# A change to a kernel

A Trainium2 kernel in Tile for eight cores. Each change is traced through the code before it is run; then its result is given, and at the end why.

## The inputs

From the reference program:

~~~python
D_MODEL = 1024
BATCH = 1
SEQ = 1024
DEPTH = 1
GRID_W = 64
CTX_LEN = 256
D_POOL = 1024
POOL_GROUPS = 4
POOL_WINDOWS = (2, 4, 8, 16)
POOL_GW = D_POOL // POOL_GROUPS
D_LRU = 1024
LRU_BLOCKS = 8
LRU_BW = D_LRU // LRU_BLOCKS
LRU_CONV_W = 4
LRU_C = 8.0
D_FF = 3 * D_MODEL
FFN_CONV_W = 3
N_MOD = 6
EPS = 1e-6
D_IN = D_POOL + 2 * D_LRU + 2 * D_MODEL
SPLITS = (D_POOL, D_POOL + D_LRU, D_POOL + 2 * D_LRU, D_POOL + 2 * D_LRU + D_MODEL)
kernel_name = 'hybrid_pool_rglru_convffn_dit_block'
_drawn_inputs = setup_float32
def setup_float32(seed: int = 0) -> dict:
    key = jax.random.key(0)
    ks = jax.random.split(key, 32)
    f32 = jnp.float32
    def nrm(k, shape, scale):
        return jax.random.normal(k, shape, f32) * scale
    p_lam = jax.random.uniform(ks[19], (DEPTH, 2, D_LRU), f32, 0.9, 0.999)
    return {
        'x': nrm(ks[0], (BATCH, SEQ, D_MODEL), 1.0),
        'c': nrm(ks[1], (BATCH, D_MODEL), 1.0),
        'ctx': nrm(ks[2], (BATCH, CTX_LEN, D_MODEL), 1.0),
        'c_ctx': nrm(ks[3], (D_MODEL,), 1.0),
        'w_mod': nrm(ks[4], (DEPTH, D_MODEL, N_MOD * D_MODEL), D_MODEL ** -0.5),
        'b_mod': nrm(ks[5], (DEPTH, N_MOD * D_MODEL), 0.01),
        'g_pre_mix': 1.0 + nrm(ks[6], (DEPTH, D_MODEL), 0.05),
        'g_post_mix': 1.0 + nrm(ks[7], (DEPTH, D_MODEL), 0.05),
        'g_pre_ffn': 1.0 + nrm(ks[8], (DEPTH, D_MODEL), 0.05),
        'g_post_ffn': 1.0 + nrm(ks[9], (DEPTH, D_MODEL), 0.05),
        'w_in': nrm(ks[10], (DEPTH, D_MODEL, D_IN), D_MODEL ** -0.5),
        'pool_w': nrm(ks[11], (DEPTH, POOL_GROUPS, POOL_GW, POOL_GW), POOL_GW ** -0.5),
        'pool_scale': 1.0 + nrm(ks[12], (DEPTH, D_POOL), 0.1),
        'lru_conv_w': nrm(ks[13], (DEPTH, LRU_CONV_W, D_LRU), LRU_CONV_W ** -0.5),
        'lru_conv_b': nrm(ks[14], (DEPTH, D_LRU), 0.01),
        'lru_wa': nrm(ks[15], (DEPTH, 2, LRU_BLOCKS, LRU_BW, LRU_BW), LRU_BW ** -0.5),
        'lru_ba': nrm(ks[16], (DEPTH, 2, D_LRU), 0.01),
        'lru_wx': nrm(ks[17], (DEPTH, 2, LRU_BLOCKS, LRU_BW, LRU_BW), LRU_BW ** -0.5),
        'lru_bx': nrm(ks[18], (DEPTH, 2, D_LRU), 0.01),
        'lru_lambda': jnp.log(p_lam) - jnp.log1p(-p_lam),
        'w_proj_pool': nrm(ks[20], (DEPTH, D_POOL, D_MODEL), D_POOL ** -0.5),
        'w_proj_lru': nrm(ks[21], (DEPTH, D_LRU, D_MODEL), D_LRU ** -0.5),
        'w_out': nrm(ks[22], (DEPTH, D_MODEL, D_MODEL), D_MODEL ** -0.5),
        'w_up': nrm(ks[23], (DEPTH, D_MODEL, 2 * D_FF), D_MODEL ** -0.5),
        'ffn_conv_w': nrm(ks[24], (DEPTH, FFN_CONV_W, FFN_CONV_W, 1, D_FF), 1.0 / FFN_CONV_W),
        'ffn_conv_b': nrm(ks[25], (DEPTH, D_FF), 0.01),
        'w_down': nrm(ks[26], (DEPTH, D_FF, D_MODEL), D_FF ** -0.5),
    }
def setup_float32(seed=0):
    import zlib
    import numpy as np
    out = dict(_drawn_inputs(seed))
    spreads = {}
    factors = {'ctx': 22.851,
     'b_mod': 3.164,
     'lru_conv_b': 6.088,
     'lru_ba': 64.0,
     'lru_bx': 39.628,
     'ffn_conv_b': 8.0}
    for name, (base, spread) in spreads.items():
        noise = np.random.default_rng([zlib.crc32(name.encode()), seed]).standard_normal(out[name].shape)
        drawn = base * np.exp(spread * noise) if base else spread * noise
        out[name] = __import__('jax').numpy.asarray(drawn.astype(out[name].dtype))
    for name, factor in factors.items():
        out[name] = (out[name] * factor).astype(out[name].dtype)
    return out
def setup_inputs():
    return {k: jnp.asarray(v).astype(jnp.bfloat16) for k, v in setup_float32(0).items()}
~~~

## The kernel

This version passes the check below. Parts that the changes do not touch are left out, as marked.

~~~python
import numpy as np
import ml_dtypes
import concourse.bass as bass
from concourse import mybir
from concourse.replica_groups import logical_to_physical_core_id, get_dma_mask_from_physical, CoreAddress
BF = mybir.dt.bfloat16
F32 = mybir.dt.float32
AF = mybir.ActivationFunctionType
OP = mybir.AluOpType
ET = mybir.EngineType
GROUPS = [list(range(8))]
ALL = ("core_a", "core_b", "hbm")
def input_shard_spec():
    return {
        "x": (None, ALL, None),
        "ctx": (None, ALL, None),
        "lru_conv_w": (None, None, ALL),
        "lru_conv_b": (None, ALL),
        "lru_wa": (None, None, ALL, None, None),
        "lru_wx": (None, None, ALL, None, None),
        "lru_ba": (None, None, ALL),
        "lru_bx": (None, None, ALL),
# ... lines 23 to 26 left out
def pool_factors():
    facs = []
    for w in (2, 4, 8, 16):
        def one(n):
            pos = np.arange(n)
            lo = np.clip(pos - w // 2, 0, n)
            hi = np.clip(pos + w - w // 2, 0, n)
            j = np.arange(n)
            m = ((j[None] >= lo[:, None]) & (j[None] < hi[:, None])).astype(np.float64)
            return m / (hi - lo)[:, None]
        r, c = one(16), one(64)
        p = np.arange(128)
        rr = np.stack([r[:, 2 * t + p // 64].T for t in range(8)], axis=1)
        cc = c[:, p % 64].T
        facs.append(np.concatenate([rr.reshape(128, 128), cc], axis=1))
    return np.stack(facs).astype(np.float32)
class Arena:
    def __init__(self, pool):
        self.pool, self.taken = pool, []
    def __call__(self, name, shape, dtype, first, last):
        size = int(np.prod(shape[1:])) * (4 if dtype == F32 else 2)
        size = (size + 31) // 32 * 32
        at = 0
        live = sorted((o, o + s) for o, s, f, l in self.taken if not (l < first or f > last))
        for lo, hi in live:
            if at + size <= lo:
                break
            at = max(at, hi)
        self.taken.append((at, size, first, last))
        return self.pool.tile(shape, dtype, name=name, offset=at)
    def top(self):
        return max(o + s for o, s, _, _ in self.taken)
def kernel(tc, ins, outs):
    nc = tc.nc
    out = outs[0]
    eye = np.eye(128)
    ident_d = nc.inline_tensor(np.stack([eye, -eye]).astype(ml_dtypes.bfloat16), name="ident_c")
    fac_d = nc.inline_tensor(pool_factors(), name="poolfac_c")
    with tc.sbuf_pool(name="small", bufs=1) as sm, tc.sbuf_pool(name="arena", bufs=1) as big, \
            tc.psum_pool(name="psum", bufs=1) as pp, \
            tc.manual_schedule():
        A = Arena(big)
        uid = [0]
        def P(bank, dtype=F32, banks=1):
            uid[0] += 1
            n = banks * (512 if dtype == F32 else 1024)
            return pp.tile([128, n], dtype, name=f"ps{uid[0]}", offset=bank * 2048)
        def small(name, shape, dtype=F32):
            return sm.tile(shape, dtype, name=name)
        def after(inst, on):
            tc.add_manual_dep(inst.ins, on.ins.name, mybir.DependencyInfo(mybir.DependencyClass.Sync, mybir.DependencyReason.DATA),
                              reason="keep the DMA queues free for the exchange")
            return inst
        zeros = small("zeros", [128, 512], BF)
        nc.vector.memset(zeros[:], 0.0)
        crow = small("crow", [16, 128], BF)
        xown = small("xown", [128, 1024], BF)
        cown = small("cown", [32, 1024], BF)
        ident2 = small("ident2", [128, 2, 128], BF)
        ident, nident = ident2[:, 0, :], ident2[:, 1, :]
        nc.sync.dma_start(out=crow[0:8, :], in_=ins["c"][0].rearrange("(k p) -> k p", p=128))
        nc.sync.dma_start(out=crow[8:16, :], in_=ins["c_ctx"][:].rearrange("(k p) -> k p", p=128))
        nc.sync.dma_start(out=xown[:], in_=ins["x"][0])
        nc.sync.dma_start(out=cown[:], in_=ins["ctx"][0])
        nc.sync.dma_start(out=ident2[:], in_=ident_d[:, :, :].rearrange("a p c -> p a c"))
        pid = nc.sync.partition_id()
        wmod1 = A("wmod1", [128, 8, 256], BF, 0, 0)
        w_mod_v = ins["w_mod"][0].rearrange("(k p) c -> p k c", p=128)
        nc.sync.dma_start(out=wmod1[:], in_=w_mod_v[:, :, bass.ds(pid * 256, 256)])
        st_a = small("st_a", [21, 128], BF)
        st_b = small("st_b", [66, 128], BF)
        rows = {}
        nrow = {0: 0, 1: 0}
        def vrow(eng, which, key, ap, n):
            at = nrow[which]
            rows[key] = (which, at)
            eng.dma_start(out=(st_a, st_b)[which][at:at + n, :], in_=ap)
            nrow[which] += n
# ... lines 105 to 108 left out
        vrow(nc.gpsimd, 0, "conv_b", ins["lru_conv_b"][:, :], 1)
        vrow(nc.gpsimd, 0, "ba", ins["lru_ba"][0], 2)
        vrow(nc.gpsimd, 0, "bx", ins["lru_bx"][0], 2)
        win = [A(f"win{b}", [128, 8, 128], BF, 0, 2) for b in range(3)]
        wing = A("wing", [128, 8, 256], BF, 0, 2)
        w_in_v = ins["w_in"][0].rearrange("(k p) c -> p k c", p=128)
        def load_win(b):
            return nc.sync.dma_start(out=win[b][:], in_=w_in_v[:, :, bass.ds(pid * 128 + b * 1024, 128)])
        fac = small("fac", [128, 192])
        nc.sync.dma_start(out=fac[:], in_=fac_d[bass.ds(pid // 2, 1), :, :].rearrange("g p f -> (g p) f"))
        load_win(1)
        wa = small("wa", [128, 2, 128], BF)
        wx = small("wx", [128, 2, 128], BF)
        nc.sync.dma_start(out=wa[:], in_=ins["lru_wa"][0].rearrange("s o c d -> c (s o) d"))
        nc.sync.dma_start(out=wx[:], in_=ins["lru_wx"][0].rearrange("s o c d -> c (s o) d"))
        eps = small("eps", [128, 1])
        nc.vector.memset(eps[:], 1e-6)
        dummy = small("dummy", [128, 1])
        nc.scalar.activation(dummy[:], eps[:], AF.Tanh)
        def warm(n, bank):
            p = P(bank)
            for _ in range(n):
                nc.tensor.matmul(p[:], lhsT=zeros[:, 0:128], rhs=zeros[:], start=True, stop=True)
        warm(11, 7)
        vca = small("vca", [128, 21])
        vcb = small("vcb", [128, 66])
        def col(key, i=0, n=1):
            which, o = rows[key]
            return (vca, vcb)[which][:, o + i:o + i + n]
        ssq = small("ssq", [128, 2])
        junk = small("junk", [128, 1024], BF)
        junka = small("junka", [128, 1024], BF)
        rstd = small("rstd", [128, 2])
        sendh = [A(f"sendh{i}", [128, 2, 160], BF, 0, 2) for i in range(4)]
        cth = small("cth", [16, 128])
        nc.scalar.activation(cth[:], crow[:], AF.Tanh, scale=0.5)
        csil = small("csil", [16, 128])
        csr = small("csr", [16, 128], BF)
        csb = small("csb", [128, 2, 8], BF)
        nc.vector.scalar_tensor_tensor(csil[:], cth[:], 1.0, crow[:], OP.add, OP.mult)
        nc.vector.tensor_scalar(csr[:], csil[:], 0.5, None, OP.mult)
        nc.scalar.activation(dummy[:], eps[:], AF.Sqrt)
        pcs = P(0, BF)
        nc.tensor.transpose(pcs[:, 0:16], csr[:], ident[0:16, 0:16])
        nc.scalar.copy(csb[:].rearrange("p a k -> p (a k)"), pcs[:, 0:16])
        nc.vector.scalar_tensor_tensor(junk[:], xown[:], 1.0, xown[:], OP.mult, OP.mult, accum_out=ssq[:, 0:1])
        sqc = small("sqc", [32, 2])
        nc.scalar.activation(junka[0:32, 0:512], cown[:, 0:512], AF.Square, accum_out=sqc[:, 0:1])
        nc.scalar.activation(rstd[:, 0:1], ssq[:, 0:1], AF.Sqrt, scale=1.0 / 1024, bias=eps[:])
        nc.scalar.activation(junka[0:32, 512:1024], cown[:, 512:1024], AF.Square, accum_out=sqc[:, 1:2])
        nc.vector.scalar_tensor_tensor(sqc[:, 0:1], sqc[:, 0:1], 1.0 / 1024, eps[0:32, :], OP.mult, OP.add)
        nc.scalar.activation(rstd[0:32, 1:2], sqc[:, 1:2], AF.Sqrt, scale=1.0 / 1024, bias=sqc[:, 0:1])
        dgx = small("dgx", [128, 128], BF)
        dgc = small("dgc", [32, 32], BF)
        nc.vector.reciprocal(rstd[:, 0:1], rstd[:, 0:1])
        nc.vector.tensor_scalar(dgx[:], ident, rstd[:, 0:1], None, OP.mult)
        ptv = [P(3 + i)[:, 0:320].rearrange("p (k t) -> p k t", k=2) for i in range(4)]
        pva = P(1, BF)
        nc.tensor.transpose(pva[:, 0:21], st_a[:], ident[0:21, 0:21])
        pm = P(2)
        for b in range(2):
            for k in range(8):
                nc.tensor.matmul(pm[:, 2 * b:2 * b + 2], lhsT=wmod1[:, k, b * 128:(b + 1) * 128], rhs=csb[:, :, k],
                                 start=k == 0, stop=k == 7)
        for k in range(8):
            nc.tensor.matmul(ptv[k // 2][:, k % 2, 0:128], lhsT=xown[:, k * 128:(k + 1) * 128], rhs=dgx[:], start=True, stop=True)
        nc.vector.tensor_copy(vca[:], pva[:, 0:21])
        nc.vector.reciprocal(rstd[0:32, 1:2], rstd[0:32, 1:2])
        nc.vector.tensor_scalar(dgc[:], ident2[0:32, 0, 0:32], rstd[0:32, 1:2], None, OP.mult)
        for k in range(8):
            nc.tensor.matmul(ptv[k // 2][:, k % 2, 128:160], lhsT=cown[:, k * 128:(k + 1) * 128], rhs=dgc[:], start=True, stop=True)
        warm(13, 7)
        modl1 = small("modl1", [128, 2, 2])
        nc.vector.tensor_tensor(modl1[:], pm[:, 0:4].rearrange("p (b j) -> p b j", j=2),
# ... lines 183 to 191 left out
        hA = [A(f"hA{i}", [128, 8, n, 160], BF, 0, 2) for i, (_, n) in enumerate(hK)]
        def hk(k):
            return hA[k // 2][:, :, k % 2, :]
        upc = A("upc", [128, 259], BF, 1, 2)
        upx = A("upx", [128, 1027], BF, 1, 2)
        pmat = A("pmat", [128, 8, 16, 64], BF, 0, 1)
        def make_pmat(eng, t):
            eng.tensor_tensor(pmat[:, t], fac[:, 128:192].unsqueeze(1).to_broadcast([128, 16, 64]),
                              fac[:, t * 16:(t + 1) * 16].unsqueeze(2).to_broadcast([128, 16, 64]), OP.mult)
        with tc.collective(replica_groups=GROUPS, shared_outs=[moda1[:]] + [h[:] for h in hA], sems=5) as cc:
            inc_m = cc.remote_dma_broadcast_einops(moda1[:], modl1[:].rearrange("p b j -> p (b j)"), remote_sem=cc.sems[4], repeat="R p f -> S p R f")
            for i, (k0, n) in enumerate(hK):
                inc = cc.remote_dma_broadcast_einops(hA[i][:].rearrange("p r k t -> p r (k t)"),
                                                     sendh[i][:].rearrange("p k t -> p (k t)"),
                                                     remote_sem=cc.sems[i], repeat="R p f -> S p R f")
            cc.wait_inc(cc.sems[4], inc_m, acquire=[moda1[:]])
            nc.gpsimd.memset(upc[:, 0:2], 0.0)
            nc.gpsimd.memset(upc[:, 258:259], 0.0)
            nc.gpsimd.memset(upx[:, 0:2], 0.0)
            nc.gpsimd.memset(upx[:, 1026:1027], 0.0)
            cc.wait_inc(cc.sems[0], inc, acquire=[hA[0][:]])
            make_pmat(nc.gpsimd, 6)
            for i in range(1, 4):
                cc.wait_inc(cc.sems[i], inc, acquire=[hA[i][:]])
        mod1 = moda1[:].rearrange("p r (b j) -> p (r b) j", j=2)
        lam = col("lam", 0, 2)
        nlam = small("nlam", [128, 2])
        nc.vector.tensor_scalar(nlam[:], lam, -1.0, None, OP.mult)
        alam = small("alam", [128, 2])
        nc.vector.tensor_tensor(alam[:], lam, nlam[:], OP.max)
# ... lines 222 to 226 left out
        hba = small("hba", [128, 4])
# ... lines 228 to 231 left out
        sc_x = small("sc_x", [128, 8])
# ... lines 233 to 236 left out
        held = nc.vector.tensor_copy(shb[:], mod1[:, 0:8, :])
        def bc(v):
            return v.unsqueeze(2).to_broadcast([128, 8, 128])
        w1x = A("w1x", [128, 8, 128], BF, 0, 2)
# ... lines 241 to 248 left out
        spl = small("spl", [128, 2])
        nc.vector.scalar_tensor_tensor(spl[:], nlam[:], 0.0, llam[:], OP.max, OP.add)
        cs = small("cs", [128, 2])
        nc.vector.tensor_scalar(cs[:], spl[:], -4.0, None, OP.mult)
        ncs = small("ncs", [128, 2])
        nc.vector.tensor_scalar(ncs[:], spl[:], 4.0, None, OP.mult)
        for t in range(4):
            make_pmat(nc.vector, t)
        after(load_win(0), held)
        nc.sync.dma_start(out=wing[:], in_=w_in_v[:, :, bass.ds(pid * 256 + 3072, 256)])
        load_win(2)
        vrow(nc.sync, 1, "b_mod2", ins["b_mod"][0, bass.ds(pid * 512 + 2048, 512)].rearrange("(k p) -> k p", p=128), 4)
        chain = []
        def paced(tile, src, n, lag=3):
            step = tile.shape[1] // n
            for q in range(n):
                d = nc.sync.dma_start(out=tile[:, q * step:(q + 1) * step], in_=src[:, q * step:(q + 1) * step])
                if len(chain) >= lag:
                    after(d, chain[-lag])
                chain.append(d)
# ... lines 269 to 272 left out
        for w, key in ((wpp, "w_proj_pool"), (wpl, "w_proj_lru")):
            paced(w, ins[key][0].rearrange("(k p) c -> p k c", p=128), 4)
        def hx(k, half):
            return hk(k)[:, half * 4:half * 4 + 4, 0:128]
        pu = [P(5), P(6), P(7)]
# ... lines 278 to 286 left out
        for p, o, n, src in ((pcv[2], 768, 512, lambda k: upx[:, 512 + k:1024 + k]), (pcv[1], 256, 512, lambda k: upx[:, k:k + 512]),
# ... lines 288 to 290 left out
            if o == 256:
                nc.scalar.activation(xc[:, o:o + n], p[:, :n], AF.Identity, bias=col("conv_b"))
            else:
                nc.vector.tensor_scalar(xc[:, o:o + n], p[:, :n], col("conv_b"), None, OP.add)
        nc.gpsimd.tensor_tensor(win[0][:], win[0][:], bc(sc_x[:]), OP.mult)
        nc.gpsimd.tensor_copy(xc[:, 1280:1536], xc[:, 0:256])
        pup = [P(7), P(6)]
        def u_pool(tt):
            t = tt % 4
            for k in range(8):
                nc.tensor.matmul(pup[tt // 4][:, t * 128:(t + 1) * 128], lhsT=hk(k)[:, tt, 0:128],
                                 rhs=win[0][:, k, :], start=k == 0, stop=k == 7)
        u_pool(0)
        u_pool(1)
        pb2 = P(5)
        for b in range(3):
            for k in range(8):
                lhsT = wing[:, k, b * 128:(b + 1) * 128] if b < 2 else win[2][:, k, :]
                nc.tensor.matmul(pb2[:, b:b + 1], lhsT=lhsT, rhs=shb[:, k, 0:1], start=k == 0, stop=k == 7)
        bg = small("bg", [128, 3])
        nc.vector.tensor_scalar(bg[:, 0:2], pb2[:, 0:2], 0.5, None, OP.mult)
        nc.vector.tensor_copy(bg[:, 2:3], pb2[:, 2:3])
        def gate(w, d, bank):
            p = P(bank, banks=3)
            if d == 0:
                parts = ((256, 0, 256), (512, 256, 512), (1024, 768, 512))
                view = p[:, 256:1536]
            else:
                parts = ((0, 256, 512), (512, 768, 512), (1024, 0, 256))
                view = p[:, 0:1280]
            for po, xo, n in parts:
                nc.tensor.matmul(p[:, po:po + n], lhsT=w[:, d, :], rhs=xc[:, xo:xo + n], start=True, stop=True)
            return view
        xcd = (xc[:, 0:1280], xc[:, 256:1536])
        a, T, a2, ti = [], [], [], []
        for d in range(2):
            a.append(A(f"a{d}", [128, 1280], F32, 1, 2))
            T.append(A(f"T{d}", [128, 1280], BF, 1, 2))
            a2.append(A(f"a2{d}", [128, 1280], BF, 1, 2))
            ti.append(A(f"ti{d}", [128, 1280], BF, 1, 2))
        tr = [A(f"tr{d}", [128, 1280], F32, 1, 2) for d in range(2)]
        up = A("up", [128, 8, 128], BF, 1, 1)
        for d in range(2):
            nc.scalar.activation(tr[d][:], gate(wa, d, 3 - 3 * d), AF.Tanh, scale=0.5, bias=hba[:, d:d + 1])
            nc.scalar.activation(a[d][:], tr[d][:], AF.Exp, scale=cs[:, d:d + 1], bias=cs[:, d:d + 1])
            if d == 0:
                u_pool(2)
                u_pool(3)
                nc.vector.tensor_copy(up[:, 0:4, :].rearrange("p t c -> p (t c)"), pup[0][:])
        for d in range(2):
            nc.scalar.activation(T[d][:], tr[d][:], AF.Tanh, scale=ncs[:, d:d + 1], bias=ncs[:, d:d + 1])
        nc.gpsimd.tensor_tensor(wing[:, :, 128:256], wing[:, :, 128:256], bc(sc_x[:]), OP.mult)
        for t in (4, 5, 7):
            make_pmat(nc.vector, t)
        for tt in range(4, 8):
            u_pool(tt)
        nc.vector.tensor_copy(up[:, 4:8, :].rearrange("p t c -> p (t c)"), pup[1][:])
        nc.vector.tensor_tensor(win[2][:], win[2][:], bc(sc_x[:]), OP.mult)
        for d in range(2):
            nc.scalar.activation(ti[d][:], gate(wx, d, 3 - 3 * d), AF.Tanh, scale=0.5, bias=hba[:, 2 + d:3 + d])
        for d in range(2):
            nc.gpsimd.tensor_tensor(a2[d][:], a[d][:], a[d][:], OP.mult)
        for key, n in (("pool_scale", 8), ("g_post_mix", 8), ("g_pre_ffn", 8), ("g_post_ffn", 8)):
            vrow(nc.gpsimd, 1, key, ins[key][0].rearrange("(k p) -> k p", p=128), n)
        vrow(nc.gpsimd, 1, "fcw", ins["ffn_conv_w"][0].rearrange("a b o (k p) -> (a b o k) p", p=128), 27)
        vrow(nc.gpsimd, 1, "fcb", ins["ffn_conv_b"][0].rearrange("(k p) -> k p", p=128), 3)
        nc.vector.tensor_tensor(wing[:, :, 0:128], wing[:, :, 0:128], bc(sc_x[:]), OP.mult)
        nc.vector.scalar_tensor_tensor(a2[0][:], a2[0][:], 1.0, T[0][:], OP.add, OP.mult)
        send0 = A("send0", [128, 8, 128], BF, 1, 2)
        for half in range(2):
            p = P(7 - half)
            for t in range(8):
                nc.tensor.matmul(p[:], lhsT=up[:, t, :], rhs=pmat[:, t, half * 8:half * 8 + 8, :], start=t == 0, stop=False)
            for t in range(4):
                nc.tensor.matmul(p[:, t * 128:(t + 1) * 128], lhsT=up[:, half * 4 + t, :], rhs=nident, start=False, stop=t == 3)
            nc.vector.tensor_copy(send0[:, half * 4:(half + 1) * 4, :], p[:].rearrange("p (s t) -> p s t", s=4))
            if half == 0:
                nc.vector.tensor_scalar(ti[0][:], ti[0][:], 1.0, None, OP.add)
                nc.vector.scalar_tensor_tensor(a2[1][:], a2[1][:], 1.0, T[1][:], OP.add, OP.mult)
        nc.vector.tensor_tensor(ti[0][:], ti[0][:], xcd[0], OP.mult)
        for d in range(2):
            nc.scalar.activation(T[d][:], a2[d][:], AF.Sqrt, scale=0.25)
        nc.scalar.activation(dummy[:], eps[:], AF.Gelu_apprx_tanh)
        nc.gpsimd.tensor_scalar(ti[1][:], ti[1][:], 1.0, 1.0, OP.add, OP.mult)
        nc.gpsimd.tensor_tensor(ti[1][:], ti[1][:], xcd[1], OP.mult)
        recv0 = A("recv0", [128, 8, 128], BF, 1, 3)
        def a2a(dst, src, f):
            with tc.collective(replica_groups=GROUPS, shared_outs=[dst[:]], sems=1) as cc:
                inc = cc.remote_dma_broadcast_einops(dst[:].rearrange(f), src, remote_sem=cc.sems[0], rearrange="R p S f -> S p R f")
                cc.wait_inc(cc.sems[0], inc, acquire=[dst[:]])
        a2a(recv0, send0[:], "p r t -> p r t")
        h = T
        nc.vector.tensor_tensor(ti[0][:], ti[0][:], T[0][:], OP.mult)
        nc.vector.tensor_tensor_scan(h[0][:], a[0][:], ti[0][:], 0.0, OP.mult, OP.add)
        nc.vector.tensor_tensor(ti[1][:], ti[1][:], T[1][:], OP.mult)
        nc.vector.tensor_tensor_scan(h[1][:, ::-1], a[1][:, ::-1], ti[1][:, ::-1], 0.0, OP.mult, OP.add)
        wmod2 = A("wmod2", [128, 8, 512], BF, 2, 3)
        paced(wmod2, w_mod_v[:, :, bass.ds(pid * 512 + 2048, 512)], 2)
        wout = A("wout", [128, 8, 1024], BF, 2, 3)
        w_out_v = ins["w_out"][0].rearrange("(k p) c -> p k c", p=128)
        paced(wout[:, 0:4], w_out_v[:, 0:4], 2)
        send1 = A("send1", [128, 8, 2, 128], BF, 1, 2)
        gl = A("gl", [128, 1024], BF, 1, 2)
        for b, bank in ((2, 3), (0, 0), (1, 6)):
            for half in range(2):
                p = P(bank + half)
                for k in range(8):
                    lhsT = wing[:, k, b * 128:(b + 1) * 128] if b < 2 else win[2][:, k, :]
                    nc.tensor.matmul(p[:], lhsT=lhsT, rhs=hx(k, half), start=k == 0, stop=k == 7)
                if b == 2:
                    nc.scalar.activation(gl[:, half * 512:(half + 1) * 512], p[:], AF.Gelu_apprx_tanh, bias=bg[:, 2:3])
                else:
                    sent = nc.scalar.activation(send1[:, half * 4:(half + 1) * 4, b, :], p[:].rearrange("p (s t) -> p s t", s=4), AF.Tanh,
                                         scale=0.5, bias=bg[:, b:b + 1])
        recv1 = A("recv1", [128, 8, 2, 128], BF, 1, 3)
        recv2 = A("recv2", [128, 8, 128], BF, 1, 3)
        moda2 = small("moda2", [128, 8, 4])
        modl2 = small("modl2", [128, 4])
        send2 = A("send2", [128, 1024], BF, 1, 2)
        nc.vector.tensor_tensor(send2[:], h[0][:, 256:1280], h[1][:, 0:1024], OP.add)
        nc.vector.tensor_tensor(send2[:], send2[:], gl[:], OP.mult)
        pvb = P(5, BF)
        nc.tensor.transpose(pvb[:, 0:66], st_b[:], ident[0:66, 0:66])
        nc.vector.tensor_copy(vcb[:], pvb[:, 0:66])
        pm2 = P(2)
        for b in range(4):
            for k in range(8):
                nc.tensor.matmul(pm2[:, b:b + 1], lhsT=wmod2[:, k, b * 128:(b + 1) * 128], rhs=csb[:, 0, k:k + 1],
                                 start=k == 0, stop=k == 7)
        nc.vector.tensor_tensor(modl2[:], pm2[:, 0:4], col("b_mod2", 0, 4), OP.add)
        with tc.collective(replica_groups=GROUPS, shared_outs=[recv1[:], recv2[:], moda2[:]], sems=3) as cc:
            inc2 = cc.remote_dma_broadcast_einops(recv2[:], send2[:].rearrange("p (s t) -> p s t", s=8), remote_sem=cc.sems[0],
                                                  rearrange="R p S f -> S p R f")
            inc1 = cc.remote_dma_broadcast_einops(recv1[:].rearrange("p r b t -> p r (b t)"), send1[:].rearrange("p s b t -> p s (b t)"),
                                                  remote_sem=cc.sems[1], rearrange="R p S f -> S p R f")
            incm = cc.remote_dma_broadcast_einops(moda2[:], modl2[:], remote_sem=cc.sems[2], repeat="R p f -> S p R f")
            cc.wait_inc(cc.sems[0], inc2, acquire=[recv2[:]])
            cc.wait_inc(cc.sems[1], inc1, acquire=[recv1[:]])
            cc.wait_inc(cc.sems[2], incm, acquire=[moda2[:]])
        for q in range(2):
            after(nc.sync.dma_start(out=wout[:, 4 + q * 2:6 + q * 2], in_=w_out_v[:, 4 + q * 2:6 + q * 2]), sent)
        wup = A("wup", [128, 8, 2, 384], BF, 3, 4)
        w_up_v = ins["w_up"][0].rearrange("(k p) c -> p k c", p=128)
        for hh in range(2):
            nc.sync.dma_start(out=wup[:, :, hh, :], in_=w_up_v[:, :, bass.ds(pid * 384 + hh * 3072, 384)])
        mod2 = moda2[:].rearrange("p r b -> p (r b)")
        ga1, sh2, sc2, ga2 = (mod2[:, i * 8:(i + 1) * 8] for i in range(4))
        ypT = A("ypT", [128, 8, 128], BF, 3, 3)
        for half in range(2):
            p = P(5 - half)
            for j4 in range(4):
                j = half * 4 + j4
                for i in range(2):
                    nc.tensor.matmul(p[:, j4 * 128:(j4 + 1) * 128], lhsT=pw[:, j // 2, i, (j % 2) * 128:(j % 2 + 1) * 128],
                                     rhs=recv0[:, 2 * (j // 2) + i, :], start=i == 0, stop=i == 1)
            nc.vector.tensor_tensor(ypT[:, half * 4:half * 4 + 4, :], p[:].rearrange("p (j t) -> p j t", j=4),
# ... lines 447 to 449 left out
        mT = [A(f"mT{h}", [128, 4, 128], BF, 3, 3) for h in range(2)]
        def project(w, src, gate0, dst, bank):
            for half in range(2):
                p = P(bank + half)
# ... lines 454 to 469 left out
        nc.vector.scalar_tensor_tensor(gp1[:], ga1, 0.5, col("g_post_mix", 0, 8), OP.mult, OP.mult)
        nc.vector.tensor_tensor(gp2[:], ga2, col("g_post_ffn", 0, 8), OP.mult)
        nc.vector.scalar_tensor_tensor(sc_f[:], sc2, 1.0, col("g_pre_ffn", 0, 8), OP.add, OP.mult)
        grow = [small(f"grow{gi}", [128, 1024], BF) for gi in range(2)]
        def gain_row(gi, bank):
            for half in range(2):
                p = P(bank + half)
                for k in range(4):
                    kk = half * 4 + k
                    nc.tensor.matmul(p[:, k * 128:(k + 1) * 128], lhsT=(gp1, gp2)[gi][:, kk:kk + 1].to_broadcast([128, 128]), rhs=ident, start=True, stop=True)
                nc.scalar.copy(grow[gi][:, half * 512:(half + 1) * 512], p[:])
        gain_row(0, 2)
        def part_rstd(parts, scale, name, beside=None):
            n = len(parts)
            sq = small(f"sq_{name}", [128, n])
# ... lines 485 to 505 left out
        def sum_xv(i):
            c = slice(*mixcols[i])
            nc.vector.scalar_tensor_tensor(junk[:, c], v[:, c], 2.0, xown[:, c], OP.mult, OP.mult, accum_out=sx_[:, i:i + 1])
# ... lines 509 to 550 left out
        with tc.collective(replica_groups=GROUPS, shared_outs=[t[:] for t in h2A], sems=4) as cc:
            for i in range(4):
                inc = cc.remote_dma_broadcast_einops(h2A[i][:].rearrange("p r k t -> p r (k t)"), h2T[i][:].rearrange("p k t -> p (k t)"),
                                                     remote_sem=cc.sems[i], repeat="R p f -> S p R f")
                cc.wait_inc(cc.sems[i], inc, acquire=[h2A[i][:]])
        sent = last
        x1 = A("x1", [128, 1024], F32, 3, 5)
# ... lines 558 to 564 left out
        PE_TAPS = ((1, 4, 7), (1, 4, 7), (1, 4, 7))
# ... lines 566 to 568 left out
                nc.gpsimd.tensor_scalar(fdiag[:, i, b, :], ident, col("fcw", t * 3 + b), 0.0, OP.mult, OP.add)
# ... lines 570 to 578 left out
        def h2x(k, half):
            i, j = kchunk[k]
            return h2A[i][:, half * 4:half * 4 + 4, j, :]
        def up_mm(b, hh, bank):
            p = [P(bank), P(bank + 1)]
            for k in range(8):
                for half in range(2):
                    nc.tensor.matmul(p[half][:], lhsT=wup[:, k, hh, b * 128:(b + 1) * 128], rhs=h2x(k, half), start=k == 0, stop=k == 7)
            return p
        def evac_g(b, p):
            for half in range(2):
                nc.scalar.copy(gp[b][:, 1 + half * 8:9 + half * 8, 1:65], p[half][:].rearrange("p (r c) -> p r c", r=8))
        def evac_u(b, p):
            for half in range(2):
                nc.scalar.copy(us[b][:, half * 512:(half + 1) * 512], p[half][:])
        def tap(b, t, lo=0, n=16):
            return gp[b][:, lo + t // 3:lo + t // 3 + n, t % 3:t % 3 + 64]
        def conv_pe(b, bank):
            p = [P(bank), P(bank + 1)]
            for half in range(2):
                for i, t in enumerate(PE_TAPS[b]):
                    nc.tensor.matmul(p[half][:], lhsT=fdiag[:, i, b, :], rhs=tap(b, t, half * 8, 8), start=i == 0, stop=i == len(PE_TAPS[b]) - 1)
            return p
        def conv_dve(b, p, mid=None):
            c = cv[b % 2]
            c3 = c[:].rearrange("p (r c) -> p r c", r=16)
# ... lines 605 to 617 left out
        def glu(b):
            nc.vector.tensor_tensor(ge[b][:], ge[b][:], us[b][:], OP.mult)
            a2a(gur[b], ge[b][:].rearrange("p (s t) -> p s t", s=8), "p r t -> p r t")
# ... lines 621 to 658 left out
        with tc.collective(replica_groups=GROUPS, shared_outs=[yall[:]], sems=4) as cc:
            for arm in tc.SwitchCoreId([ET.Pool], n=128):
# ... lines 661 to 667 left out
                if rank == 0:
                    for q in range(4):
                        cc.wait_inc(cc.sems[q], sum(bin(m).count("1") for m in masks), acquire=[yall[:, q]])
        for q in range(4):
            nc.sync.dma_start(out=out[0].rearrange("(r p) d -> p r d", p=128)[:, :, q * 256:(q + 1) * 256], in_=yall[:, q])
        print("arena bytes", A.top())
~~~

## The check

Each version is built for the chip and then run in the instruction-level simulator with its race detector on. The run must end, and the outputs must be finite and agree with the reference within bounds. A version can fail by a data race, a semaphore race, a deadlock, NaN or inf, wrong values, a read of memory that it has not written, or a refusal by the build. The simulator fills memory that was never written with NaN and refuses most reads of bytes that still belong to an earlier tile. Tile gives a tile its slot at its first write; tiles of one tag take their slots in the order in which the code first writes them, while other ready work may be reordered; a deadlock over slots is found when the kernel is built.

## Change 1, to the kernel above

~~~diff
--- before.py
+++ after.py
@@ -33,13 +33,9 @@
             hi = np.clip(pos + w - w // 2, 0, n)
             j = np.arange(n)
             m = ((j[None] >= lo[:, None]) & (j[None] < hi[:, None])).astype(np.float64)
-            return m / (hi - lo)[:, None]
-        r, c = one(16), one(64)
-        p = np.arange(128)
-        rr = np.stack([r[:, 2 * t + p // 64].T for t in range(8)], axis=1)
-        cc = c[:, p % 64].T
-        facs.append(np.concatenate([rr.reshape(128, 128), cc], axis=1))
-    return np.stack(facs).astype(np.float32)
+            return (m / (hi - lo)[:, None]).T
+        facs.append(np.concatenate([np.kron(one(16), np.eye(8)), np.kron(np.eye(2), one(64))], axis=1))
+    return np.stack(facs).astype(ml_dtypes.bfloat16)
 class Arena:
     def __init__(self, pool):
         self.pool, self.taken = pool, []
@@ -86,9 +82,9 @@
         ident, nident = ident2[:, 0, :], ident2[:, 1, :]
         nc.sync.dma_start(out=crow[0:8, :], in_=ins["c"][0].rearrange("(k p) -> k p", p=128))
         nc.sync.dma_start(out=crow[8:16, :], in_=ins["c_ctx"][:].rearrange("(k p) -> k p", p=128))
-        nc.sync.dma_start(out=xown[:], in_=ins["x"][0])
-        nc.sync.dma_start(out=cown[:], in_=ins["ctx"][0])
-        nc.sync.dma_start(out=ident2[:], in_=ident_d[:, :, :].rearrange("a p c -> p a c"))
+        nc.scalar.dma_start(out=xown[:], in_=ins["x"][0])
+        nc.scalar.dma_start(out=cown[:], in_=ins["ctx"][0])
+        nc.gpsimd.dma_start(out=ident2[:], in_=ident_d[:, :, :].rearrange("a p c -> p a c"))
         pid = nc.sync.partition_id()
         wmod1 = A("wmod1", [128, 8, 256], BF, 0, 0)
         w_mod_v = ins["w_mod"][0].rearrange("(k p) c -> p k c", p=128)
@@ -114,7 +110,7 @@
         w_in_v = ins["w_in"][0].rearrange("(k p) c -> p k c", p=128)
         def load_win(b):
             return nc.sync.dma_start(out=win[b][:], in_=w_in_v[:, :, bass.ds(pid * 128 + b * 1024, 128)])
-        fac = small("fac", [128, 192])
+        fac = small("fac", [128, 256], BF)
         nc.sync.dma_start(out=fac[:], in_=fac_d[bass.ds(pid // 2, 1), :, :].rearrange("g p f -> (g p) f"))
         load_win(1)
         wa = small("wa", [128, 2, 128], BF)
@@ -129,7 +125,7 @@
             p = P(bank)
             for _ in range(n):
                 nc.tensor.matmul(p[:], lhsT=zeros[:, 0:128], rhs=zeros[:], start=True, stop=True)
-        warm(11, 7)
+        warm(9, 7)
         vca = small("vca", [128, 21])
         vcb = small("vcb", [128, 66])
         def col(key, i=0, n=1):
@@ -145,24 +141,26 @@
         csil = small("csil", [16, 128])
         csr = small("csr", [16, 128], BF)
         csb = small("csb", [128, 2, 8], BF)
+        nc.scalar.activation(dummy[:], eps[:], AF.Sqrt)
+        nc.vector.scalar_tensor_tensor(junk[:], xown[:], 1.0, xown[:], OP.mult, OP.mult, accum_out=ssq[:, 0:1])
         nc.vector.scalar_tensor_tensor(csil[:], cth[:], 1.0, crow[:], OP.add, OP.mult)
         nc.vector.tensor_scalar(csr[:], csil[:], 0.5, None, OP.mult)
-        nc.scalar.activation(dummy[:], eps[:], AF.Sqrt)
         pcs = P(0, BF)
         nc.tensor.transpose(pcs[:, 0:16], csr[:], ident[0:16, 0:16])
-        nc.scalar.copy(csb[:].rearrange("p a k -> p (a k)"), pcs[:, 0:16])
-        nc.vector.scalar_tensor_tensor(junk[:], xown[:], 1.0, xown[:], OP.mult, OP.mult, accum_out=ssq[:, 0:1])
         sqc = small("sqc", [32, 2])
         nc.scalar.activation(junka[0:32, 0:512], cown[:, 0:512], AF.Square, accum_out=sqc[:, 0:1])
         nc.scalar.activation(rstd[:, 0:1], ssq[:, 0:1], AF.Sqrt, scale=1.0 / 1024, bias=eps[:])
         nc.scalar.activation(junka[0:32, 512:1024], cown[:, 512:1024], AF.Square, accum_out=sqc[:, 1:2])
+        nc.vector.reciprocal(rstd[:, 0:1], rstd[:, 0:1])
+        dgx = small("dgx", [128, 128], BF)
+        nc.vector.tensor_scalar(dgx[:], ident, rstd[:, 0:1], None, OP.mult)
+        nc.vector.tensor_copy(csb[:].rearrange("p a k -> p (a k)"), pcs[:, 0:16])
         nc.vector.scalar_tensor_tensor(sqc[:, 0:1], sqc[:, 0:1], 1.0 / 1024, eps[0:32, :], OP.mult, OP.add)
         nc.scalar.activation(rstd[0:32, 1:2], sqc[:, 1:2], AF.Sqrt, scale=1.0 / 1024, bias=sqc[:, 0:1])
-        dgx = small("dgx", [128, 128], BF)
         dgc = small("dgc", [32, 32], BF)
-        nc.vector.reciprocal(rstd[:, 0:1], rstd[:, 0:1])
-        nc.vector.tensor_scalar(dgx[:], ident, rstd[:, 0:1], None, OP.mult)
         ptv = [P(3 + i)[:, 0:320].rearrange("p (k t) -> p k t", k=2) for i in range(4)]
+        for k in range(8):
+            nc.tensor.matmul(ptv[k // 2][:, k % 2, 0:128], lhsT=xown[:, k * 128:(k + 1) * 128], rhs=dgx[:], start=True, stop=True)
         pva = P(1, BF)
         nc.tensor.transpose(pva[:, 0:21], st_a[:], ident[0:21, 0:21])
         pm = P(2)
@@ -170,8 +168,6 @@
             for k in range(8):
                 nc.tensor.matmul(pm[:, 2 * b:2 * b + 2], lhsT=wmod1[:, k, b * 128:(b + 1) * 128], rhs=csb[:, :, k],
                                  start=k == 0, stop=k == 7)
-        for k in range(8):
-            nc.tensor.matmul(ptv[k // 2][:, k % 2, 0:128], lhsT=xown[:, k * 128:(k + 1) * 128], rhs=dgx[:], start=True, stop=True)
         nc.vector.tensor_copy(vca[:], pva[:, 0:21])
         nc.vector.reciprocal(rstd[0:32, 1:2], rstd[0:32, 1:2])
         nc.vector.tensor_scalar(dgc[:], ident2[0:32, 0, 0:32], rstd[0:32, 1:2], None, OP.mult)
@@ -194,10 +190,6 @@
             return hA[k // 2][:, :, k % 2, :]
         upc = A("upc", [128, 259], BF, 1, 2)
         upx = A("upx", [128, 1027], BF, 1, 2)
-        pmat = A("pmat", [128, 8, 16, 64], BF, 0, 1)
-        def make_pmat(eng, t):
-            eng.tensor_tensor(pmat[:, t], fac[:, 128:192].unsqueeze(1).to_broadcast([128, 16, 64]),
-                              fac[:, t * 16:(t + 1) * 16].unsqueeze(2).to_broadcast([128, 16, 64]), OP.mult)
         with tc.collective(replica_groups=GROUPS, shared_outs=[moda1[:]] + [h[:] for h in hA], sems=5) as cc:
             inc_m = cc.remote_dma_broadcast_einops(moda1[:], modl1[:].rearrange("p b j -> p (b j)"), remote_sem=cc.sems[4], repeat="R p f -> S p R f")
             for i, (k0, n) in enumerate(hK):
@@ -210,7 +202,11 @@
             nc.gpsimd.memset(upx[:, 0:2], 0.0)
             nc.gpsimd.memset(upx[:, 1026:1027], 0.0)
             cc.wait_inc(cc.sems[0], inc, acquire=[hA[0][:]])
-            make_pmat(nc.gpsimd, 6)
+            vrow(nc.sync, 1, "b_mod2", ins["b_mod"][0, bass.ds(pid * 512 + 2048, 512)].rearrange("(k p) -> k p", p=128), 4)
+            for key, n in (("pool_scale", 8), ("g_post_mix", 8), ("g_pre_ffn", 8), ("g_post_ffn", 8)):
+                vrow(nc.gpsimd, 1, key, ins[key][0].rearrange("(k p) -> k p", p=128), n)
+            vrow(nc.gpsimd, 1, "fcw", ins["ffn_conv_w"][0].rearrange("a b o (k p) -> (a b o k) p", p=128), 27)
+            vrow(nc.gpsimd, 1, "fcb", ins["ffn_conv_b"][0].rearrange("(k p) -> k p", p=128), 3)
             for i in range(1, 4):
                 cc.wait_inc(cc.sems[i], inc, acquire=[hA[i][:]])
         mod1 = moda1[:].rearrange("p r (b j) -> p (r b) j", j=2)
@@ -252,12 +248,9 @@
         nc.vector.tensor_scalar(cs[:], spl[:], -4.0, None, OP.mult)
         ncs = small("ncs", [128, 2])
         nc.vector.tensor_scalar(ncs[:], spl[:], 4.0, None, OP.mult)
-        for t in range(4):
-            make_pmat(nc.vector, t)
         after(load_win(0), held)
         nc.sync.dma_start(out=wing[:], in_=w_in_v[:, :, bass.ds(pid * 256 + 3072, 256)])
         load_win(2)
-        vrow(nc.sync, 1, "b_mod2", ins["b_mod"][0, bass.ds(pid * 512 + 2048, 512)].rearrange("(k p) -> k p", p=128), 4)
         chain = []
         def paced(tile, src, n, lag=3):
             step = tile.shape[1] // n
@@ -295,10 +288,10 @@
         nc.gpsimd.tensor_tensor(win[0][:], win[0][:], bc(sc_x[:]), OP.mult)
         nc.gpsimd.tensor_copy(xc[:, 1280:1536], xc[:, 0:256])
         pup = [P(7), P(6)]
-        def u_pool(tt):
-            t = tt % 4
+        def u_pool(j):
             for k in range(8):
-                nc.tensor.matmul(pup[tt // 4][:, t * 128:(t + 1) * 128], lhsT=hk(k)[:, tt, 0:128],
+                tok = hk(k)[:, :, 0:128].rearrange("p r (a c) -> p r a c", a=2)[:, :, :, j * 8:(j + 1) * 8]
+                nc.tensor.matmul(pup[j // 4][:, (j % 4) * 128:(j % 4 + 1) * 128], lhsT=tok,
                                  rhs=win[0][:, k, :], start=k == 0, stop=k == 7)
         u_pool(0)
         u_pool(1)
@@ -329,55 +322,85 @@
             a2.append(A(f"a2{d}", [128, 1280], BF, 1, 2))
             ti.append(A(f"ti{d}", [128, 1280], BF, 1, 2))
         tr = [A(f"tr{d}", [128, 1280], F32, 1, 2) for d in range(2)]
-        up = A("up", [128, 8, 128], BF, 1, 1)
+        up = A("up", [128, 8, 128], BF, 1, 2)
+        vt = A("vt", [128, 1024], BF, 1, 2)
+        vk = A("vk", [128, 8, 128], BF, 1, 2)
+        send0 = A("send0", [128, 8, 128], BF, 1, 2)
+        send1 = A("send1", [128, 8, 2, 128], BF, 1, 2)
+        gl = A("gl", [128, 1024], BF, 1, 2)
+        def up_out(h):
+            nc.vector.tensor_copy(up[:, h * 4:h * 4 + 4, :].rearrange("p t c -> p (t c)"), pup[h][:])
+        def row_mean(h):
+            p = P(7 - h)
+            for j in range(4):
+                nc.tensor.matmul(p[:, j * 128:(j + 1) * 128], lhsT=up[:, h * 4 + j, :], rhs=fac[:, 0:128], start=True, stop=True)
+            nc.vector.tensor_copy(vt[:].rearrange("p (r j c) -> p j r c", r=16, j=8)[:, h * 4:h * 4 + 4],
+                                  p[:].rearrange("p (j r c) -> p j r c", j=4, r=16))
+        def to_tokens(h):
+            p = P(7 - h, BF)
+            for t in range(4):
+                nc.tensor.transpose(p[:, t * 128:(t + 1) * 128], vt[:, (h * 4 + t) * 128:(h * 4 + t + 1) * 128], ident)
+            nc.vector.tensor_copy(vk[:, h * 4:h * 4 + 4, :].rearrange("p t c -> p (t c)"), p[:, 0:512])
+        def col_mean(h):
+            p = P(7 - h)
+            for t in range(4):
+                nc.tensor.matmul(p[:, t * 128:(t + 1) * 128], lhsT=vk[:, h * 4 + t, :], rhs=fac[:, 128:256], start=True, stop=False)
+            for j in range(8):
+                nc.tensor.matmul(p[:].rearrange("p (r c) -> p r c", r=8)[:, :, j * 8:(j + 1) * 8], lhsT=up[:, j, :],
+                                 rhs=nident[:, h * 64:(h + 1) * 64], start=False, stop=j == 7)
+            nc.vector.tensor_copy(send0[:, h * 4:(h + 1) * 4, :], p[:].rearrange("p (s t) -> p s t", s=4))
+        def gate_mm(b, half, bank):
+            p = P(bank)
+            for k in range(8):
+                lhsT = wing[:, k, b * 128:(b + 1) * 128] if b < 2 else win[2][:, k, :]
+                nc.tensor.matmul(p[:], lhsT=lhsT, rhs=hx(k, half), start=k == 0, stop=k == 7)
+            return p
         for d in range(2):
             nc.scalar.activation(tr[d][:], gate(wa, d, 3 - 3 * d), AF.Tanh, scale=0.5, bias=hba[:, d:d + 1])
             nc.scalar.activation(a[d][:], tr[d][:], AF.Exp, scale=cs[:, d:d + 1], bias=cs[:, d:d + 1])
             if d == 0:
                 u_pool(2)
                 u_pool(3)
-                nc.vector.tensor_copy(up[:, 0:4, :].rearrange("p t c -> p (t c)"), pup[0][:])
+                up_out(0)
+        for j in range(4, 8):
+            u_pool(j)
+        nc.vector.tensor_tensor(win[2][:], win[2][:], bc(sc_x[:]), OP.mult)
+        nc.gpsimd.tensor_tensor(wing[:, :, 128:256], wing[:, :, 128:256], bc(sc_x[:]), OP.mult)
+        for d in range(2):
+            p = gate(wx, d, 3 - 3 * d)
+            nc.scalar.activation(ti[d][:], p, AF.Tanh, scale=0.5, bias=hba[:, 2 + d:3 + d])
+            if d == 0:
+                row_mean(0)
+                up_out(1)
+            else:
+                row_mean(1)
         for d in range(2):
             nc.scalar.activation(T[d][:], tr[d][:], AF.Tanh, scale=ncs[:, d:d + 1], bias=ncs[:, d:d + 1])
-        nc.gpsimd.tensor_tensor(wing[:, :, 128:256], wing[:, :, 128:256], bc(sc_x[:]), OP.mult)
-        for t in (4, 5, 7):
-            make_pmat(nc.vector, t)
-        for tt in range(4, 8):
-            u_pool(tt)
-        nc.vector.tensor_copy(up[:, 4:8, :].rearrange("p t c -> p (t c)"), pup[1][:])
-        nc.vector.tensor_tensor(win[2][:], win[2][:], bc(sc_x[:]), OP.mult)
-        for d in range(2):
-            nc.scalar.activation(ti[d][:], gate(wx, d, 3 - 3 * d), AF.Tanh, scale=0.5, bias=hba[:, 2 + d:3 + d])
         for d in range(2):
             nc.gpsimd.tensor_tensor(a2[d][:], a[d][:], a[d][:], OP.mult)
-        for key, n in (("pool_scale", 8), ("g_post_mix", 8), ("g_pre_ffn", 8), ("g_post_ffn", 8)):
-            vrow(nc.gpsimd, 1, key, ins[key][0].rearrange("(k p) -> k p", p=128), n)
-        vrow(nc.gpsimd, 1, "fcw", ins["ffn_conv_w"][0].rearrange("a b o (k p) -> (a b o k) p", p=128), 27)
-        vrow(nc.gpsimd, 1, "fcb", ins["ffn_conv_b"][0].rearrange("(k p) -> k p", p=128), 3)
+        nc.vector.tensor_scalar(ti[0][:], ti[0][:], 1.0, None, OP.add)
+        pg = {}
+        pg[2, 0] = gate_mm(2, 0, 3)
+        to_tokens(0)
         nc.vector.tensor_tensor(wing[:, :, 0:128], wing[:, :, 0:128], bc(sc_x[:]), OP.mult)
+        pg[2, 1] = gate_mm(2, 1, 4)
+        to_tokens(1)
         nc.vector.scalar_tensor_tensor(a2[0][:], a2[0][:], 1.0, T[0][:], OP.add, OP.mult)
-        send0 = A("send0", [128, 8, 128], BF, 1, 2)
-        for half in range(2):
-            p = P(7 - half)
-            for t in range(8):
-                nc.tensor.matmul(p[:], lhsT=up[:, t, :], rhs=pmat[:, t, half * 8:half * 8 + 8, :], start=t == 0, stop=False)
-            for t in range(4):
-                nc.tensor.matmul(p[:, t * 128:(t + 1) * 128], lhsT=up[:, half * 4 + t, :], rhs=nident, start=False, stop=t == 3)
-            nc.vector.tensor_copy(send0[:, half * 4:(half + 1) * 4, :], p[:].rearrange("p (s t) -> p s t", s=4))
-            if half == 0:
-                nc.vector.tensor_scalar(ti[0][:], ti[0][:], 1.0, None, OP.add)
-                nc.vector.scalar_tensor_tensor(a2[1][:], a2[1][:], 1.0, T[1][:], OP.add, OP.mult)
+        pg[0, 0] = gate_mm(0, 0, 0)
+        col_mean(0)
+        col_mean(1)
+        nc.vector.scalar_tensor_tensor(a2[1][:], a2[1][:], 1.0, T[1][:], OP.add, OP.mult)
         nc.vector.tensor_tensor(ti[0][:], ti[0][:], xcd[0], OP.mult)
         for d in range(2):
             nc.scalar.activation(T[d][:], a2[d][:], AF.Sqrt, scale=0.25)
         nc.scalar.activation(dummy[:], eps[:], AF.Gelu_apprx_tanh)
-        nc.gpsimd.tensor_scalar(ti[1][:], ti[1][:], 1.0, 1.0, OP.add, OP.mult)
-        nc.gpsimd.tensor_tensor(ti[1][:], ti[1][:], xcd[1], OP.mult)
         recv0 = A("recv0", [128, 8, 128], BF, 1, 3)
         def a2a(dst, src, f):
             with tc.collective(replica_groups=GROUPS, shared_outs=[dst[:]], sems=1) as cc:
                 inc = cc.remote_dma_broadcast_einops(dst[:].rearrange(f), src, remote_sem=cc.sems[0], rearrange="R p S f -> S p R f")
                 cc.wait_inc(cc.sems[0], inc, acquire=[dst[:]])
+        nc.gpsimd.tensor_scalar(ti[1][:], ti[1][:], 1.0, 1.0, OP.add, OP.mult)
+        nc.gpsimd.tensor_tensor(ti[1][:], ti[1][:], xcd[1], OP.mult)
         a2a(recv0, send0[:], "p r t -> p r t")
         h = T
         nc.vector.tensor_tensor(ti[0][:], ti[0][:], T[0][:], OP.mult)
@@ -389,19 +412,13 @@
         wout = A("wout", [128, 8, 1024], BF, 2, 3)
         w_out_v = ins["w_out"][0].rearrange("(k p) c -> p k c", p=128)
         paced(wout[:, 0:4], w_out_v[:, 0:4], 2)
-        send1 = A("send1", [128, 8, 2, 128], BF, 1, 2)
-        gl = A("gl", [128, 1024], BF, 1, 2)
-        for b, bank in ((2, 3), (0, 0), (1, 6)):
-            for half in range(2):
-                p = P(bank + half)
-                for k in range(8):
-                    lhsT = wing[:, k, b * 128:(b + 1) * 128] if b < 2 else win[2][:, k, :]
-                    nc.tensor.matmul(p[:], lhsT=lhsT, rhs=hx(k, half), start=k == 0, stop=k == 7)
-                if b == 2:
-                    nc.scalar.activation(gl[:, half * 512:(half + 1) * 512], p[:], AF.Gelu_apprx_tanh, bias=bg[:, 2:3])
-                else:
-                    sent = nc.scalar.activation(send1[:, half * 4:(half + 1) * 4, b, :], p[:].rearrange("p (s t) -> p s t", s=4), AF.Tanh,
-                                         scale=0.5, bias=bg[:, b:b + 1])
+        for b, half, bank in ((2, 0, 0), (2, 1, 0), (0, 0, 0), (0, 1, 1), (1, 0, 2), (1, 1, 5)):
+            p = pg[b, half] if (b, half) in pg else gate_mm(b, half, bank)
+            if b == 2:
+                nc.scalar.activation(gl[:, half * 512:(half + 1) * 512], p[:], AF.Gelu_apprx_tanh, bias=bg[:, 2:3])
+            else:
+                sent = nc.scalar.activation(send1[:, half * 4:(half + 1) * 4, b, :], p[:].rearrange("p (s t) -> p s t", s=4), AF.Tanh,
+                                            scale=0.5, bias=bg[:, b:b + 1])
         recv1 = A("recv1", [128, 8, 2, 128], BF, 1, 3)
         recv2 = A("recv2", [128, 8, 128], BF, 1, 3)
         moda2 = small("moda2", [128, 8, 4])
@@ -409,10 +426,10 @@
         send2 = A("send2", [128, 1024], BF, 1, 2)
         nc.vector.tensor_tensor(send2[:], h[0][:, 256:1280], h[1][:, 0:1024], OP.add)
         nc.vector.tensor_tensor(send2[:], send2[:], gl[:], OP.mult)
-        pvb = P(5, BF)
+        pvb = P(3, BF)
         nc.tensor.transpose(pvb[:, 0:66], st_b[:], ident[0:66, 0:66])
         nc.vector.tensor_copy(vcb[:], pvb[:, 0:66])
-        pm2 = P(2)
+        pm2 = P(4)
         for b in range(4):
             for k in range(8):
                 nc.tensor.matmul(pm2[:, b:b + 1], lhsT=wmod2[:, k, b * 128:(b + 1) * 128], rhs=csb[:, 0, k:k + 1],
@@ -437,7 +454,7 @@
         ga1, sh2, sc2, ga2 = (mod2[:, i * 8:(i + 1) * 8] for i in range(4))
         ypT = A("ypT", [128, 8, 128], BF, 3, 3)
         for half in range(2):
-            p = P(5 - half)
+            p = P(7 - half)
             for j4 in range(4):
                 j = half * 4 + j4
                 for i in range(2):
~~~

### Trace

1. Hunks, in order.
 - `pool_factors`: now two 128×128 matrices, `kron(one(16), eye(8))` and `kron(eye(2), one(64))`, in bf16.
 - Loads of `xown` and `cown` move to the ACT queue, and `ident2` to the Pool queue.
 - `fac` becomes [128,256] BF. The first warm-up drops from 11 to 9 matmuls.
 - Norm prologue: `dummy` Sqrt, the `ssq` pass and `dgx` move earlier. `csb` is copied by VectorE from `pcs` (bank 0). The `xown` matmuls (banks 3-6) move before `pva` (bank 1) and `pm` (bank 2).
 - `pmat` and `make_pmat` go. The `vrow` loads into `st_b` move into the first collective.
 - `u_pool(j)`: the stationary operand now gathers 16 rows × 8 columns of tokens; banks 7 and 6.
 - `up` now kept to phase 2, new `vt` and `vk`, early `send0`, `send1`, `gl`; new `row_mean`, `to_tokens`, `col_mean` on banks 7 and 6; `gate_mm` on banks 3, 4, 0, 1, 2, 5.
 - `pvb` moves to bank 3, `pm2` to bank 4, and the `ypT` matmuls to banks 7 and 6.

2. Factors. `one(n)` now returns `(m / ...).T`, so it is [input, output]. `kron(one(16), eye(8))` is indexed row*8+c on both sides; 16*8 = 128. `kron(eye(2), one(64))` is 128×128. The concatenation is [128,256], which matches `fac` and the DMA of one group `pid // 2`. Both sides are bf16, so the sync-queue DMA does not cast.

3. Prologue. Does `dgx` read `rstd[:, 0:1]` before its writer? `ssq` is written by the `junk` pass, ACT's Sqrt writes `rstd`, VectorE takes the reciprocal, then `dgx` follows. `ident` arrives by DMA into `ident2`, whose tracked dependency covers every reader. `csb` is written by `nc.vector.tensor_copy(... pcs[:, 0:16])` ahead of the `pm` matmuls in code order. A read of PSUM in bf16 by VectorE is legal. ACT waits on VectorE's `ssq`, and VectorE's wait on `sqc` comes after ACT can produce it, so no cycle forms.

4. `st_b` rows. The order is `b_mod2` 4, four keys of 8 each, `fcw` 27, `fcb` 3: 4+32+27+3 = 66. `b_mod2` still comes first on index 1. `b_mod2` uses `nc.sync`, where `pid` lives. `pvb` reads `st_b` much later. This place is in order.

5. `u_pool`. `hk(k)[:, :, 0:128]` is [128,8,128]; the split with a=2 gives c=64; the slice gives [128,8,2,8], 128 columns. Partition of the output is (2r+a)*8+c = row*8+c, which is the index that `fac[:, 0:128]` expects. For j=0 columns 0-7 of the grid, for j=7 columns 56-63. All ranks of `hA` are acquired before. `win[0]` is scaled by Pool before. Banks: j 0-3 in bank 7, j 4-7 in bank 6, each group closed before the next one's start in the bank, so the cleared bits hurt nothing there.

6. `row_mean(0)`. A new tile on bank 7 is written after `up_out(0)` read `pup[0]`. It uses `up` slots 0-3, written by that copy. Its four matmuls are each single, `start=True, stop=True`. Output columns (j, row, c) are copied into `vt` at row*64+j*8+c for j 0-3. `row_mean(1)` follows `up_out(1)` and fills j 4-7 through bank 6. So `vt` is complete before the first transpose.

7. `to_tokens(h)`. Transposes t=0..3 of `vt` columns (h*4+t)*128 write a bf16 PSUM tile, unit step, even counts; the copy takes 0:512 into `vk` slots h*4..h*4+3. No accumulation is involved, so bits cleared between transposes do not matter.

8. `gate_mm` banks. `gate(wx,0)` holds banks 3-5 and `gate(wx,1)` 0-2. `pg[2,0]` in bank 3 and `pg[2,1]` in 4 come after the read into `ti[0]`; `pg[0,0]` in bank 0 after the read into `ti[1]`. Later uses are 1, 2, 5, then `pvb` 3 and `pm2` 4 after the Gelu reads. `win[2]` is scaled after `pb2` read it raw and before `gate_mm(2, 0, 3)`; `wing[:, :, 0:128]` is scaled before `gate_mm(0, 0, 0)`. No bank is reused ahead of its reader.

9. `col_mean(0)`, tile P(7), one 2 KiB bank. First loop: `lhsT=vk[:, h * 4 + t, :], rhs=fac[:, 128:256], start=True, stop=False`. Do the four starts harm one another, given that something adds on later? The Trainium skill's PSUM page states that a first matmul of a group clears the written bits of the whole bank on the quadrants written, not only of its own columns, and that a later matmul without the flag overwrites where the bit is clear.
 - t=0: bits set on columns 0-127.
 - t=1: whole bank cleared, bits set on 128-255 only.
 - t=2: bits set on 256-383 only.
 - t=3: bits set on 384-511 only. The data in 0-383 stays, with bits clear.

10. Second loop: `p[:].rearrange("p (r c) -> p r c", r=8)[:, :, j * 8:(j + 1) * 8]`, `start=False`. j=0 writes columns r*64+0..7 for r 0-7. For r 0-5 (columns below 384) the bit is clear, so `-up` overwrites the column mean. For r 6 and 7 it adds. j=3 and j=7 touch other columns, 24-31 and 56-63 of each row, with the same split. Together the eight cover each column exactly once, so no later write repairs it.

11. Is there a line that closes this? The removed code had `start=t == 0` over the full 512 columns, so one start covered the bank and every later addition met a set bit. The new loop has a start in each of the four regions and leaves all four groups open. VectorE writes cannot set the bits, and no memset or other start intervenes. The matmuls run in order on TensorE, so this happens on every schedule.

12. Effect. `send0` holds, in 384 of 512 tokens per half, only -u in place of mean - u; the last 128 are right. `col_mean(1)` on bank 6 repeats it. For the width-2 group the mean over four tokens is about half of u in size, so the pool branch is altered plainly for 6 of 8 ranks' tokens. Everything stays finite: the old data is finite and fully written.

13. Remaining places. `nident[:, h*64:(h+1)*64]` picks partitions of rows h*8..h*8+7, as intended, and outputs 64 columns into 8×8. Is the write of 64 elements with a stepped output legal? The PSUM page speaks of a strided matmul output setting bits only where it addresses, so it is legal though slow. `send0` and `up` are declared for phases 1-2 and used there. The arena loses the 16 KiB `pmat` and gains `vt` and `vk`, 2 KiB each; growth is not a concern. `conv_dve`, `input_shard_spec`, `part_rstd` and `project` are partly unseen, but need not decide anything.

14. Weighing: order, banks, shapes and staging hold up. By the PSUM page's rule, the four starts in one bank before the subtraction lose the mean on three quarters of the tokens. The forecast is a run that ends with finite outputs that differ from the reference beyond the bounds.

Verdict before the run: it gives wrong values (chance of passing: 4 in 100).

### Result

The version was refused by the build.

~~~text
AssertionError: matmul: the stationary operand (lhsT) lowers to [[2560, 128], [320, 8], [64, 2], [1, 8]], which must be a [K, M] pattern with exactly one free dimension (got 4 dims including the partition dim); slice or rearrange lhsT so its free dims merge (the compiler back end: "RHS AP can only have one free dimension")
~~~

## Trying a fix

The build refuses the stationary operand of `u_pool`. `hk(k)` has rank step 2·160 = 320, so `tok` is eight ranks at 320, two rows at 64 and eight columns at 1. These three free dims cannot merge, and lhsT may have only one. The change's `tok` line set this off; step 5 counted only its 128 columns. The repair needs one free dim, such as one contiguous run. Rank `j`'s 128 tokens are one, and they are two whole grid rows, which suit `kron(eye(2), one(64))`. So the column mean goes first, its evacuation permutes `vt` to (j, row, c), and the row mean follows the transposes. This avoids a copy of all tokens. The fault of steps 9 to 11 sits in the same final sum; one full-bank zero start mends it.

~~~diff
--- before.py
+++ after.py
@@ -291,5 +291,5 @@
         def u_pool(j):
             for k in range(8):
-                tok = hk(k)[:, :, 0:128].rearrange("p r (a c) -> p r a c", a=2)[:, :, :, j * 8:(j + 1) * 8]
+                tok = hk(k)[:, j, 0:128]
                 nc.tensor.matmul(pup[j // 4][:, (j % 4) * 128:(j % 4 + 1) * 128], lhsT=tok,
                                  rhs=win[0][:, k, :], start=k == 0, stop=k == 7)
@@ -331,10 +331,10 @@
         def up_out(h):
             nc.vector.tensor_copy(up[:, h * 4:h * 4 + 4, :].rearrange("p t c -> p (t c)"), pup[h][:])
-        def row_mean(h):
+        def col_mean(h):
             p = P(7 - h)
-            for j in range(4):
-                nc.tensor.matmul(p[:, j * 128:(j + 1) * 128], lhsT=up[:, h * 4 + j, :], rhs=fac[:, 0:128], start=True, stop=True)
-            nc.vector.tensor_copy(vt[:].rearrange("p (r j c) -> p j r c", r=16, j=8)[:, h * 4:h * 4 + 4],
-                                  p[:].rearrange("p (j r c) -> p j r c", j=4, r=16))
+            for t in range(4):
+                nc.tensor.matmul(p[:, t * 128:(t + 1) * 128], lhsT=up[:, h * 4 + t, :], rhs=fac[:, 128:256], start=True, stop=True)
+            nc.vector.tensor_copy(vt[:].rearrange("p (j r c) -> p r j c", j=8, r=16)[:, h * 8:h * 8 + 8],
+                                  p[:].rearrange("p (r j c) -> p r j c", r=8, j=8))
         def to_tokens(h):
             p = P(7 - h, BF)
@@ -342,11 +342,12 @@
                 nc.tensor.transpose(p[:, t * 128:(t + 1) * 128], vt[:, (h * 4 + t) * 128:(h * 4 + t + 1) * 128], ident)
             nc.vector.tensor_copy(vk[:, h * 4:h * 4 + 4, :].rearrange("p t c -> p (t c)"), p[:, 0:512])
-        def col_mean(h):
+        def row_mean(h):
             p = P(7 - h)
+            nc.tensor.matmul(p[:], lhsT=zeros[:, 0:128], rhs=zeros[:], start=True, stop=False)
+            for j in range(8):
+                nc.tensor.matmul(p[:].rearrange("p (r c) -> p r c", r=8)[:, :, j * 8:(j + 1) * 8], lhsT=vk[:, j, :],
+                                 rhs=fac[:, h * 64:(h + 1) * 64].rearrange("p (r c) -> p r c", r=8), start=False, stop=False)
             for t in range(4):
-                nc.tensor.matmul(p[:, t * 128:(t + 1) * 128], lhsT=vk[:, h * 4 + t, :], rhs=fac[:, 128:256], start=True, stop=False)
-            for j in range(8):
-                nc.tensor.matmul(p[:].rearrange("p (r c) -> p r c", r=8)[:, :, j * 8:(j + 1) * 8], lhsT=up[:, j, :],
-                                 rhs=nident[:, h * 64:(h + 1) * 64], start=False, stop=j == 7)
+                nc.tensor.matmul(p[:, t * 128:(t + 1) * 128], lhsT=up[:, h * 4 + t, :], rhs=nident, start=False, stop=t == 3)
             nc.vector.tensor_copy(send0[:, h * 4:(h + 1) * 4, :], p[:].rearrange("p (s t) -> p s t", s=4))
         def gate_mm(b, half, bank):
@@ -371,8 +372,8 @@
             nc.scalar.activation(ti[d][:], p, AF.Tanh, scale=0.5, bias=hba[:, 2 + d:3 + d])
             if d == 0:
-                row_mean(0)
+                col_mean(0)
                 up_out(1)
             else:
-                row_mean(1)
+                col_mean(1)
         for d in range(2):
             nc.scalar.activation(T[d][:], tr[d][:], AF.Tanh, scale=ncs[:, d:d + 1], bias=ncs[:, d:d + 1])
@@ -388,6 +389,6 @@
         nc.vector.scalar_tensor_tensor(a2[0][:], a2[0][:], 1.0, T[0][:], OP.add, OP.mult)
         pg[0, 0] = gate_mm(0, 0, 0)
-        col_mean(0)
-        col_mean(1)
+        row_mean(0)
+        row_mean(1)
         nc.vector.scalar_tensor_tensor(a2[1][:], a2[1][:], 1.0, T[1][:], OP.add, OP.mult)
         nc.vector.tensor_tensor(ti[0][:], ti[0][:], xcd[0], OP.mult)
~~~

Every stationary operand of the pool path is now one run of 128. The zero matmul sets the bits of all 512 columns, so the row means and `-up` both add. Tile sizes, banks and stage order stay. Risks are the stepped 8×8 PSUM output, the three-dim copy into `vt`, bf16 rounding of the factors, and faults elsewhere in this wide change that the refusal hid. A pass is likelier than not. Chance of passing: 77 in 100.

The patched version passed the check.

The run confirms that the patched operands build and that the final sum passes, in the simulator only, not on a chip. The patch cures the build fault. It gives up the row-mean-first order, so "stage order" did not all "stay": `col_mean` now precedes `to_tokens` and `row_mean` follows it. It adds one zero matmul per half. The need for that start or for the rearranged `rhs` is not proven.

## Why change 1 failed

The rule is the message's own: the stationary operand is a [K, M] pattern with exactly one free dimension. The build applies it to the pattern's steps, whatever the column count. Before the change `lhsT=hk(k)[:, tt, 0:128]`, one contiguous run, kept these lines within it.

The second fault falls under the bank rule that step 9 takes from the Trainium skill's PSUM page. The build stopped first, so this fault was not run. The removed loop was protected by its single `start=t == 0` over all 512 columns.

On a chip. The build refuses this version, so no program exists and nothing reaches a chip.

The trace in hindsight. Step 5 went wrong. It unfolded the slice to [128,8,2,8], counted 128 columns, checked the token order and the banks, and never asked whether a stationary operand may have three free dims. The `hA` shape `[128, 8, n, 160]` and the slice showed that nothing merges; every other printed lhsT has a single free dim, such as `up[:, t, :]`. Step 13 did test a stepped pattern, but only on the matmul output, and the patched version keeps an output of that kind and passes.

Step 14 repeats the error where it says that shapes hold up, and its forecast of a run that ends with finite, wrong outputs is false, since nothing was run. Steps 9 to 12 describe a second fault that holds by the PSUM page but was hidden by the refusal. The patched version does not have it: in each half one zero matmul starts the whole bank and sets all its bits, and every later matmul of the sum has `start=False` and adds.

To carry over. When a change alters how a matmul's stationary operand is sliced or rearranged, write out its step and count pairs from the tile's layout and check that the free dims merge into one.
